# A change to a kernel

A Trainium2 kernel in Tile for eight cores. Each change is traced through the code before it is run; then its result is given, and at the end why.

## The inputs

From the reference program:

~~~python
D_MODEL = 2048
BATCH = 1
SEQ = 256
DEPTH = 2
PLE_DIM = 256
EPS = 1e-6
QBLK = 128
NEG_INF = -1e30
BIG = 1e6
NSA_HEADS = 8
NSA_KV = 2
NSA_GROUP = NSA_HEADS // NSA_KV
NSA_HD = 128
CMP_STRIDE = 16
CMP_LEN = 2 * CMP_STRIDE
SEL_LEN = 64
SEL_TOPK = 16
WIN = 512
N_BRANCH = 3
DIFF_HEADS = 8
DIFF_QK = 64
DIFF_V = 2 * DIFF_QK
A_Q = NSA_HEADS * NSA_HD
A_KV = NSA_KV * NSA_HD
A_GATE = NSA_HEADS * N_BRANCH
B_QK = DIFF_HEADS * 2 * DIFF_QK
B_V = DIFF_HEADS * DIFF_V
ATTN_IN = A_Q + 6 * A_KV + A_GATE + 2 * B_QK + B_V
MIX_OUT = A_Q + B_V
LRU_W = D_MODEL
LRU_BLOCKS = 8
LRU_BW = LRU_W // LRU_BLOCKS
CONV_W = 4
LRU_C = 8.0
D_FF = -(-8 * D_MODEL // (3 * 256)) * 256
N_ATTN = (DEPTH + 1) // 2
N_REC = DEPTH // 2
kernel_name = "hybrid_nsa_diff_rglru_trunk"
~~~

The reference program's inputs, by name, type and shape, before any split over the cores:

~~~text
x: bfloat16 [1, 256, 2048]
p: bfloat16 [2, 1, 256, 256]
g_mix: bfloat16 [2, 2048]
g_ffn: bfloat16 [2, 2048]
g_ple: bfloat16 [2, 2048]
g_final: bfloat16 [2048]
w_in_attn: bfloat16 [1, 2048, 5656]
cmp_pe_k: bfloat16 [1, 32, 128]
cmp_w1_k: bfloat16 [1, 32, 128, 128]
cmp_w2_k: bfloat16 [1, 128, 128]
cmp_pe_v: bfloat16 [1, 32, 128]
cmp_w1_v: bfloat16 [1, 32, 128, 128]
cmp_w2_v: bfloat16 [1, 128, 128]
diff_lq1: bfloat16 [1, 64]
diff_lk1: bfloat16 [1, 64]
diff_lq2: bfloat16 [1, 64]
diff_lk2: bfloat16 [1, 64]
diff_subln: bfloat16 [1, 8, 128]
w_out_attn: bfloat16 [1, 2048, 2048]
w_in_rec: bfloat16 [1, 2048, 4096]
conv_w: bfloat16 [1, 4, 2048]
conv_b: bfloat16 [1, 2048]
lru_wa: bfloat16 [1, 8, 256, 256]
lru_ba: bfloat16 [1, 2048]
lru_wx: bfloat16 [1, 8, 256, 256]
lru_bx: bfloat16 [1, 2048]
lru_lambda: bfloat16 [1, 2048]
w_out_rec: bfloat16 [1, 2048, 2048]
w_ffn_gate: bfloat16 [2, 2048, 5632]
w_ffn_up: bfloat16 [2, 2048, 5632]
w_ffn_down: bfloat16 [2, 5632, 2048]
w_ple_proj: bfloat16 [2, 256, 2048]
w_ple_gate: bfloat16 [2, 2048, 2048]
~~~

## The kernel

This version passes the check below. Parts that the changes do not touch are left out, as marked.

~~~python
import concourse.bass as bass
from concourse import mybir
A8 = ("core_a", "core_b", "hbm")
BF = mybir.dt.bfloat16
HF = mybir.dt.float16
F32 = mybir.dt.float32
I32 = mybir.dt.int32
ACT = mybir.ActivationFunctionType
ALU = mybir.AluOpType
AX = mybir.AxisListType
RG = [list(range(8))]
EPS = 1e-6
# ... lines 13 to 39 left out
def kernel(tc, ins, outs):
    nc = tc.nc
    V, S, PE, GP, SY = nc.vector, nc.scalar, nc.tensor, nc.gpsimd, nc.sync
    import contextlib
    es = contextlib.ExitStack()
    with es:
        cst = es.enter_context(tc.sbuf_pool(name="cst", bufs=1))
        wk = es.enter_context(tc.sbuf_pool(name="wk", bufs=2))
# ... lines 48 to 50 left out
        def acc():
            return pacc.tile([128, 4, 128], F32, name="acc")
        def small():
            return psm.tile([128, 128], F32, name="small")
        def trp(n, dt=BF):
            return ptr.tile([128, 8, 128], dt, name="trp" if dt == BF else "trh", tag="trp")
        pid_s = SY.partition_id()
        pid_v = V.partition_id()
        grp_v = V.snap(pid_v // 4)
        identf = cst.tile([128, 128], F32, name="identf")
        GP.memset(identf[:], 0.0)
        GP.affine_select(out=identf[:], in_=identf[:], compare_op=ALU.not_equal, fill=1.0, base=0,
                         pattern=[[-1, 128]], channel_multiplier=1)
        ident = cst.tile([128, 128], BF, name="ident")
        V.tensor_copy(ident[:], identf[:])
        identh = cst.tile([128, 128], HF, name="identh")
        V.tensor_copy(identh[:], identf[:])
        onesf = cst.tile([128, 128], F32, name="onesf")
        V.memset(onesf[:], 1.0)
        onec = cst.tile([128, 1], BF, name="onec")
        V.memset(onec[:], 1.0 / 2048.0)
        cmask = cst.tile([128, 128], BF, name="cmask")
        GP.memset(cmask[:], 0.0)
        GP.affine_select(out=cmask[:], in_=cmask[:], compare_op=ALU.is_ge, fill=NEG, base=0,
                         pattern=[[-1, 128]], channel_multiplier=1)
        kneg = cst.tile([128, 2, 15], BF, name="kneg")
        kval = cst.tile([128, 2, 15], F32, name="kval")
        GP.memset(kneg[:], 0.0)
        GP.memset(kval[:], 1.0)
# ... lines 80 to 177 stand in the diff
        for h in range(2):
# ... lines 179 to 199 stand in the diff
        SS = [[cst.tile([128, 8, 1], F32, name=f"SS{h}{i}") for i in range(6)] for h in range(2)]
        gi = [0, 0]
        def nextbuf(h):
# ... lines 203 to 209 stand in the diff
            sem_i[0] += 1
            inc = cc.remote_dma_broadcast_einops(dst, src, remote_sem=s, repeat="R p f -> S p R f")
            cc.wait_inc(s, inc, acquire=[dst])
        def alltoall(dst, src):
            s = cc.sems[sem_i[0]]
            sem_i[0] += 1
            inc = cc.remote_dma_broadcast_einops(dst, src, remote_sem=s, rearrange="R p S f -> S p R f")
            cc.wait_inc(s, inc, acquire=[dst])
        for h in range(2):
            ps = acc()
            pv = ps[:].rearrange("p a b -> p (a b)")
            for k in range(16):
                PE.matmul(pv[:, 0:195], X1[h][:, k, :], wkvg[:, k, :], start=(k == 0), stop=(k == 15))
            kvs = wk.tile([128, 195], HF, name="kvs")
            S.copy(kvs[:], pv[:, 0:195])
            gather(KV[h][:], kvs[:])
        dq = [cst.tile([128, 128], HF, name=f"dq{h}") for h in range(2)]
# ... lines 227 to 289 stand in the diff
        KT = cst.tile([128, 2, 2, 128], HF, name="KT")
        gg = [cst.tile([128, 3], F32, name=f"gg{h}") for h in range(2)]
        for h in range(2):
            kvf = KV[h][:].rearrange("p r c -> p (r c)")
            tp = trp(4, HF)
            for u in range(4):
                PE.transpose(tp[:, u, :], kvf[:, u * 128:(u + 1) * 128], identh[:])
            V.tensor_copy(rawT[:, :, h * 128:(h + 1) * 128], tp[:, 0:4, :])
            V.tensor_copy(sel[h][:], kvf[:, 512:1536].rearrange("p (u x) -> p u x", u=4)[:, :, bass.ds(grp_v * 128, 128)])
            gt = wk.tile([128, 3], F32, name="gt")
            V.tensor_copy(gt[:], kvf[:, bass.ds(pid_v * 3 + 1536, 3)])
            S.activation(gt[:], gt[:], ACT.Tanh, scale=0.5)
            V.tensor_scalar(out=gg[h][:], in0=gt[:], scalar1=0.5, scalar2=0.5, op0=ALU.mult, op1=ALU.add)
            tp = trp(2, HF)
            for u in range(2):
                PE.transpose(tp[:, u, :], sel[h][:, 2 * u, :], identh[:])
            V.tensor_copy(KT[:, :, h, :], tp[:, 0:2, :])
        xsel = cst.tile([128, 2, 2, 15, 4], HF, name="xsel")
        for kv in range(2):
            src = rawT[:, 2 * kv:2 * kv + 2, bass.ds(pid_v * 4, 240)].rearrange("p g (n s) -> p g n s", s=16)[:, :, :, 0:4]
            pe = col[:, 45 + 4 * kv:49 + 4 * kv].unsqueeze(1).broadcast_to([128, 15, 4])
            for g in range(2):
                V.tensor_tensor(out=xsel[:, kv, g], in0=src[:, g], in1=pe, op=ALU.add)
        ps = small()
# ... lines 314 to 325 left out
        V.tensor_tensor(out=zt[:], in0=z[:], in1=z[:], op=ALU.mult)
        V.tensor_scalar(out=zt[:], in0=zt[:], scalar1=0.044715, scalar2=1.0, op0=ALU.mult, op1=ALU.add)
        V.tensor_tensor(out=zt[:], in0=zt[:], in1=z[:], op=ALU.mult)
        S.activation(zt[:], zt[:], ACT.Tanh, scale=0.7978845608028654)
        gz = cst.tile([128, 2, 15], HF, name="gz")
        V.scalar_tensor_tensor(out=gz[:], in0=zt[:], scalar=1.0, in1=z[:], op0=ALU.add, op1=ALU.mult)
# ... lines 332 to 334 left out
        ps = small()
        PE.matmul(ps[:, 0:15], w2[:, 0, :], gz[:, 0, :], start=True, stop=True)
        V.tensor_scalar(out=kcT[:], in0=ps[:, 0:15], scalar1=0.5, scalar2=None, op0=ALU.mult)
        ps = small()
        PE.matmul(ps[0:15, :], gz[:, 1, :], w2[:, 1, :], start=True, stop=True)
        V.tensor_scalar(out=vc[0:15, :], in0=ps[0:15, :], scalar1=0.5, scalar2=None, op0=ALU.mult)
        Pc = cst.tile([128, 2, 128], HF, name="Pc")
        GP.memset(Pc[:], 0.0)
        for h in range(2):
            nk = 128 * (h + 1)
            mx = wk.tile([128, 3], F32, name="mx3")
            sm = wk.tile([128, 3], F32, name="sm3")
            P = wk.tile([128, 2, 256], HF, name="P")
            for c in range(2):
# ... lines 349 to 353 left out
                pf = ps[:, 0:h + 1, :].rearrange("p a b -> p (a b)")
# ... lines 355 to 359 left out
            V.reduce_max(mx[:, 2:3], ps[:, 0:15], axis=AX.X)
            sc = wk.tile([128, 15], F32, name="sc")
            V.tensor_scalar(out=sc[:], in0=ps[:, 0:15], scalar1=mx[:, 2:3], scalar2=None, op0=ALU.subtract)
            S.activation(sc[:], sc[:], ACT.Exp, accum_out=sm[:, 2:3])
            rc = wk.tile([128, 3], F32, name="rc3")
            V.reciprocal(rc[:], sm[:])
            V.tensor_tensor(out=rc[:, 0:2], in0=rc[:, 0:2], in1=gg[h][:, 1:3], op=ALU.mult)
            V.tensor_tensor(out=rc[:, 2:3], in0=rc[:, 2:3], in1=gg[h][:, 0:1], op=ALU.mult)
            for c in range(2):
                V.tensor_scalar(out=P[:, c, 0:nk], in0=P[:, c, 0:nk], scalar1=rc[:, c:c + 1], scalar2=None, op0=ALU.mult)
            V.scalar_tensor_tensor(out=Pc[:, h, 0:15], in0=sc[:], scalar=rc[:, 2:3], in1=kval[:, h, :], op0=ALU.mult, op1=ALU.mult)
            tp = trp(5, HF)
            n = 0
            for c in range(2):
                for kt in range(h + 1):
                    PE.transpose(tp[:, n, :], P[:, c, kt * 128:(kt + 1) * 128], identh[:])
                    n += 1
            PE.transpose(tp[:, n, :], Pc[:, h, :], identh[:])
            PT = wk.tile([128, 5, 128], HF, name="PT5")
            V.tensor_copy(PT[:, 0:n + 1, :], tp[:, 0:n + 1, :])
            ps = acc()
            n = 0
            for c in range(2):
                for kt in range(h + 1):
                    PE.matmul(ps[:, 0, :], sel[kt][:, 2 * c + 1, :], PT[:, n, :], start=(n == 0), stop=False)
# ... lines 385 to 391 stand in the diff
            hg = wk.tile([128, 2, 128], BF, name="hg")
            V.tensor_scalar(out=hg[:, 0, :], in0=H[h][:, 0, :], scalar1=col[:, gcol:gcol + 1], scalar2=None, op0=ALU.mult)
            S.activation(hg[:, 1, :], H[h][:, 1, :], ACT.Copy, scale=col[:, gcol + 1:gcol + 2])
            if final:
                tp = trp(2)
                for j in range(2):
                    PE.transpose(tp[:, j, :], hg[:, j, :], ident[:])
                hn = wk.tile([128, 2, 128], BF, name="hn", tag="us")
                V.tensor_copy(hn[:], tp[:, 0:2, :])
                hg = hn
            gather(buf[:], hg[:].rearrange("p a b -> p (a b)"))
            sq = wk.tile([128, 2, 128], BF, name="sq")
            S.activation(sq[:], H[h][:], ACT.Square)
            ps = small()
# ... lines 406 to 420 stand in the diff
            rb = wk.tile([128, 128], F32, name=f"rb{h}")
            bcast(y[:, 0:1], rb[:])
            return rb
        def out_proj(h, w, buf, attn):
# ... lines 425 to 431 stand in the diff
                                  start=(n == 0), stop=(n == 15))
                        n += 1
            V.tensor_tensor(out=H[h][:], in0=H[h][:], in1=ps[:, 0:2, :], op=ALU.add)
        HID = [cst.tile([128, 6, 128], BF, name=f"HID{h}") for h in range(2)]
        for h in range(2):
# ... lines 437 to 442 stand in the diff
                    for j in range(2):
# ... lines 444 to 450 stand in the diff
                ps = acc()
                if t0 < 4:
                    nt = 2
                    for t in range(2):
                        mm(ps[:, t, :], (t0 + t) * 128, (t0 + t + 1) * 128, 0)
                    for t in range(2):
                        mm(ps[:, 2 + t, :], (t0 + t) * 128, (t0 + t + 1) * 128, 1)
                    gsl, usl = ps[:, 0:2, :], ps[:, 2:4, :]
                else:
                    nt = 1
                    mm(ps[:, 0, :], 512, 640, 0)
                    mm(ps[:, 1, :], 512, 640, 1)
                    mm(ps[:, 2, :], 640, 704, None)
# ... lines 464 to 480 stand in the diff
            for b in range(4):
                ps = acc()
# ... lines 483 to 489 stand in the diff
                    V.tensor_copy(dst, src)
                else:
                    S.copy(dst, src)
            alltoall(nextbuf(h)[:], snd[:])
        def ffn_sum(h):
            ps = acc()
            pv = ps[:, 0:2, :].rearrange("p a b -> p (a b)")
            for r in range(8):
                PE.matmul(pv, ident[:], G[h][gi[h]][:, r, :], start=(r == 0), stop=(r == 7))
            V.tensor_tensor(out=H[h][:], in0=H[h][:], in1=ps[:, 0:2, :], op=ALU.add)
        PP = [[cst.tile([128, 2, 128], BF, name=f"PP{i}{h}") for h in range(2)] for i in range(2)]
        def ple_proj(i):
            for h in range(2):
                ps = acc()
                for j in range(2):
                    for d in range(2):
                        PE.matmul(ps[:, j, :], wpp[i][:, d, j * 128:(j + 1) * 128], pT[i][:, d, h, :], start=(d == 0), stop=(d == 1))
                S.activation(PP[i][h][:], ps[:, 0:2, :], ACT.Copy, scale=0.5)
        def ple(h, i, buf, rstd):
            ps = acc()
            for j in range(2):
                n = 0
                for r in range(8):
                    for jj in range(2):
                        PE.matmul(ps[:, j, :], wpg[i][:, 2 * r + jj, j * 128:(j + 1) * 128], buf[:, r, jj * 128:(jj + 1) * 128],
                                  start=(n == 0), stop=(n == 15))
                        n += 1
            rb = rbcast(h, rstd)
            zz = wk.tile([128, 2, 128], F32, name="gs")
            V.tensor_tensor(out=zz[:], in0=ps[:, 0:2, :], in1=rb[:].unsqueeze(1).broadcast_to([128, 2, 128]), op=ALU.mult)
            S.activation(zz[:], zz[:], ACT.Tanh, scale=0.5)
            V.scalar_tensor_tensor(out=zz[:], in0=zz[:], scalar=1.0, in1=PP[i][h][:], op0=ALU.add, op1=ALU.mult)
            V.tensor_tensor(out=H[h][:], in0=H[h][:], in1=zz[:], op=ALU.add)
# ... lines 523 to 525 left out
        V.tensor_scalar(out=lt[:, 2:4], in0=lt[:, 2:4], scalar1=1.0, scalar2=None, op0=ALU.add)
        S.activation(lt[:, 4:6], lt[:, 2:4], ACT.Ln)
        V.tensor_scalar(out=lt[:, 6:8], in0=col[:, 42:44], scalar1=-1.0, scalar2=0.0, op0=ALU.mult, op1=ALU.max)
        V.tensor_tensor(out=lt[:, 4:6], in0=lt[:, 4:6], in1=lt[:, 6:8], op=ALU.add)
        V.tensor_scalar(out=lt[:, 8:10], in0=lt[:, 4:6], scalar1=-4.0, scalar2=None, op0=ALU.mult)
        V.tensor_scalar(out=lt[:, 10:12], in0=lt[:, 4:6], scalar1=4.0, scalar2=None, op0=ALU.mult)
        hb = cst.tile([128, 4], F32, name="hb")
        V.tensor_scalar(out=hb[:], in0=col[:, 38:42], scalar1=0.5, scalar2=None, op0=ALU.mult)
        xb = cst.tile([128, 2, 259], F32, name="xb")
        GP.memset(xb[:, :, 0:3], 0.0)
        hs = cst.tile([128, 2, 256], F32, name="hs")
        def rec_in(h, buf, rstd):
            ps = acc()
            for g in range(2):
                for j in range(2):
                    n = 0
                    for r in range(8):
                        for jj in range(2):
                            PE.matmul(ps[:, 2 * g + j, :], wir[:, 2 * r + jj, g, j * 128:(j + 1) * 128],
                                      buf[:, r, jj * 128:(jj + 1) * 128], start=(n == 0), stop=(n == 15))
                            n += 1
            rb = rbcast(h, rstd)
            rbb = rb[:].unsqueeze(1).broadcast_to([128, 2, 128])
            t0 = 128 * h
            V.tensor_tensor(out=xb[:, :, 3 + t0:131 + t0], in0=ps[:, 0:2, :], in1=rbb, op=ALU.mult)
            tmp = cst.tile([128, 6, 2, 128], F32, name="tmp", tag="xN" if h == 0 else "wkvg")
            yb, xc, aa, a2 = (tmp[:, i] for i in range(4))
            th = tmp[:, 4:6].rearrange("p a b c -> p (a b) c")
            V.tensor_tensor(out=yb, in0=ps[:, 2:4, :], in1=rbb, op=ALU.mult)
            xcb = wk.tile([128, 2, 128], BF, name="xcb", tag="us")
            for j in range(2):
                V.tensor_scalar(out=xc[:, j, :], in0=xb[:, j, t0:t0 + 128], scalar1=col[:, 28 + j:29 + j],
                                scalar2=col[:, 36 + j:37 + j], op0=ALU.mult, op1=ALU.add)
                for w in range(1, 4):
                    V.scalar_tensor_tensor(out=xc[:, j, :], in0=xb[:, j, t0 + w:t0 + w + 128],
                                           scalar=col[:, 28 + 2 * w + j:29 + 2 * w + j], in1=xc[:, j, :],
                                           op0=ALU.mult, op1=ALU.add)
            S.copy(xcb[:], xc)
            gp = acc()
            for w in range(2):
                for j in range(2):
                    for d in range(2):
# ... lines 568 to 574 stand in the diff
            V.tensor_tensor(out=a2, in0=aa, in1=aa, op=ALU.mult)
            V.scalar_tensor_tensor(out=a2, in0=a2, scalar=1.0, in1=th[:, 0:2, :], op0=ALU.add, op1=ALU.mult)
            S.activation(a2, a2, ACT.Sqrt, scale=0.25)
            V.scalar_tensor_tensor(out=xc, in0=th[:, 2:4, :], scalar=1.0, in1=xc, op0=ALU.add, op1=ALU.mult)
            V.tensor_tensor(out=xc, in0=xc, in1=a2, op=ALU.mult)
            ro = wk.tile([128, 2, 128], BF, name="ro", tag="sl")
# ... lines 581 to 631 stand in the diff
~~~

## The check

Each version is built for the chip and then run in the instruction-level simulator with its race detector on. The run must end, and the outputs must be finite and agree with the reference within bounds. A version can fail by a data race, a semaphore race, a deadlock, NaN or inf, wrong values, a read of memory that it has not written, or a refusal by the build. The simulator fills memory that was never written with NaN and refuses most reads of bytes that still belong to an earlier tile. Tile gives a tile its slot at its first write; tiles of one tag take their slots in the order in which the code first writes them, while other ready work may be reordered; a deadlock over slots is found when the kernel is built.

## Change 1, to the kernel above

~~~diff
--- before.py
+++ after.py
@@ -80,98 +80,105 @@
         for t, fill in ((kneg, NEG), (kval, 0.0)):
             GP.affine_select(out=t[:], in_=t[:], compare_op=ALU.is_ge, fill=fill, base=-31,
                              pattern=[[128, 2], [-16, 15]], channel_multiplier=1)
+        issued = []
+        SYNC = mybir.DependencyInfo(mybir.DependencyClass.Sync, mybir.DependencyReason.DATA)
+        def ld(out, in_, ahead=2):
+            d = SY.dma_start(out=out, in_=in_)
+            if len(issued) >= ahead:
+                tc.add_manual_dep(d.ins, issued[-ahead], SYNC, reason="pace")
+            issued.append(d.ins.name)
+        def kview(ap):
+            return ap.rearrange("(k p) f -> p k f", p=128)
         xN = cst.tile([128, 2, 2048], BF, name="xN", tag="xN")
         xv = ins["x"][0].rearrange("(h p) d -> p h d", p=128)
-        for h in range(2):
-            SY.dma_start(out=xN[:, h, :], in_=xv[:, h, :])
+        win = kview(ins["w_in_attn"][0])
+        wkvg = cst.tile([128, 16, 195], BF, name="wkvg", tag="wkvg")
+        for h in range(2):
+            ld(xN[:, h, :], xv[:, h, :], 9)
+        gm = cst.tile([16, 128], BF, name="gm")
+        S.dma_start(out=gm[:], in_=ins["g_mix"][0].rearrange("(j p) -> j p", p=128))
+        for b in range(2):
+            ld(wkvg[:, 8 * b:8 * b + 8, :], win[:, 8 * b:8 * b + 8, bass.ds(pid_s * 195 + 1024, 195)], 9)
         st = cst.tile([64, 128], BF, name="st")
         GP.memset(st[:], 0.0)
-        def stage_rows(r0, n, src, eng=S):
+        def stage_rows(r0, n, src, eng):
             eng.dma_start(out=st[r0:r0 + n, :], in_=src)
-        stage_rows(0, 16, ins["g_mix"][0].rearrange("(j p) -> j p", p=128))
-        stage_rows(18, 4, ins["g_ffn"].rearrange("i (j p) -> (i j) p", p=128))
-        stage_rows(22, 4, ins["g_ple"].rearrange("i (j p) -> (i j) p", p=128))
-        stage_rows(26, 2, ins["g_final"].rearrange("(j p) -> j p", p=128))
-        stage_rows(28, 8, ins["conv_w"][0].rearrange("w (j p) -> (w j) p", p=128))
+        stage_rows(45, 4, ins["cmp_pe_k"][0], S)
+        stage_rows(49, 4, ins["cmp_pe_v"][0], S)
+        stage_rows(44, 1, ins["diff_subln"][0], S)
+        stage_rows(18, 4, ins["g_ffn"].rearrange("i (j p) -> (i j) p", p=128), S)
+        stage_rows(22, 4, ins["g_ple"].rearrange("i (j p) -> (i j) p", p=128), GP)
+        stage_rows(26, 2, ins["g_final"].rearrange("(j p) -> j p", p=128), GP)
+        stage_rows(28, 8, ins["conv_w"][0].rearrange("w (j p) -> (w j) p", p=128), GP)
         for r0, nm in ((36, "conv_b"), (38, "lru_ba"), (40, "lru_bx"), (42, "lru_lambda")):
-            stage_rows(r0, 2, ins[nm][0].rearrange("(j p) -> j p", p=128))
-        stage_rows(44, 1, ins["diff_subln"][0])
-        stage_rows(45, 4, ins["cmp_pe_k"][0])
-        stage_rows(49, 4, ins["cmp_pe_v"][0])
+            stage_rows(r0, 2, ins[nm][0].rearrange("(j p) -> j p", p=128), GP)
         lq = cst.tile([128, 4, 64], BF, name="lq")
         for i, nm in enumerate(("diff_lq1", "diff_lk1", "diff_lq2", "diff_lk2")):
             S.dma_start(out=lq[:, i, :], in_=ins[nm][0].partition_broadcast(128))
-        win = ins["w_in_attn"][0].rearrange("(k p) f -> p k f", p=128)
-        wkvg = cst.tile([128, 16, 195], BF, name="wkvg", tag="wkvg")
-        SY.dma_start(out=wkvg[:], in_=win[:, :, bass.ds(pid_s * 195 + 1024, 195)])
         xs = cst.tile([128, 2, 256], BF, name="xs")
         wqq = cst.tile([128, 4, 16, 128], BF, name="wqq", tag="wqq")
         for i, off in enumerate((2584, 3608, 4632, 0)):
-            SY.dma_start(out=wqq[:, i], in_=win[:, :, bass.ds(pid_s * 128 + off, 128)])
-        SY.dma_start(out=xs[:], in_=xv[:, :, bass.ds(pid_s * 256, 256)])
-        SY.dma_start(out=st[16:18, :], in_=ins["g_mix"][1, bass.ds(pid_s * 256, 256)].rearrange("(j p) -> j p", p=128))
+            for b in range(2):
+                ld(wqq[:, i, 8 * b:8 * b + 8], win[:, 8 * b:8 * b + 8, bass.ds(pid_s * 128 + off, 128)])
         w1 = cst.tile([128, 2, 4, 128], BF, name="w1")
         w2 = cst.tile([128, 2, 128], BF, name="w2")
         for i, s_ in enumerate(("k", "v")):
-            SY.dma_start(out=w1[:, i], in_=ins["cmp_w1_" + s_][0].rearrange("l d e -> d l e"))
-            SY.dma_start(out=w2[:, i], in_=ins["cmp_w2_" + s_][0])
-        pN = cst.tile([128, 2, 2, 256], BF, name="pN")
-        SY.dma_start(out=pN[:], in_=ins["p"][:, 0].rearrange("i (h p) d -> p i h d", p=128))
+            ld(w1[:, i], ins["cmp_w1_" + s_][0].rearrange("l d e -> d l e"), 3)
+            ld(w2[:, i], ins["cmp_w2_" + s_][0], 3)
+        ld(st[16:18, :], ins["g_mix"][1, bass.ds(pid_s * 256, 256)].rearrange("(j p) -> j p", p=128), 3)
+        ld(xs[:], xv[:, :, bass.ds(pid_s * 256, 256)], 3)
         wo = [cst.tile([128, 16, 256], BF, name="wo0", tag="wo"), None]
-        wgu = cst.tile([128, 16, 2, 704], BF, name="wgu")
+        for b in (1, 0):
+            ld(wo[0][:, 8 * b:8 * b + 8], kview(ins["w_out_attn"][0])[:, 8 * b:8 * b + 8])
+        CW = (256, 256, 192)
+        wgu = [None, None, None]
+        wd = [None] * 4
         wgt = cst.tile([128, 16, 2, 64], BF, name="wgt")
-        wd = cst.tile([128, 6, 2048], BF, name="wd")
-        GP.memset(wd[0:64, 5, :], 0.0)
+        def load_gu(i):
+            for c in range(3):
+                wgu[c] = cst.tile([128, 16, 2, CW[c]], BF, name=f"wgu{c}_{i}", tag=f"wgu{c}")
+                for gu, nm in enumerate(("w_ffn_gate", "w_ffn_up")):
+                    src = kview(ins[nm][i])
+                    for b in range(2):
+                        ld(wgu[c][:, 8 * b:8 * b + 8, gu, :], src[:, 8 * b:8 * b + 8, 256 * c:256 * c + CW[c]])
+        def load_dn(i):
+            dn = ins["w_ffn_down"][i]
+            for b in range(4):
+                wd[b] = cst.tile([128, 6, 512], BF, name=f"wd{b}_{i}", tag=f"wd{b}")
+                if i == 0:
+                    GP.memset(wd[b][0:64, 5, :], 0.0)
+                ld(wd[b][:, 0:5, :], dn[0:640, 512 * b:512 * b + 512].rearrange("(k p) f -> p k f", p=128))
+                ld(wd[b][64:128, 5, :], dn[640:704, 512 * b:512 * b + 512], 3)
         wpg = [None, None]
         wpp = [cst.tile([128, 2, 256], BF, name=f"wpp{i}") for i in range(2)]
         wax = cst.tile([128, 2, 2, 256], BF, name="wax")
-        def kview(ap):
-            return ap.rearrange("(k p) f -> p k f", p=128)
-        def load_ffn(i):
-            for k in range(0, 16, 4):
-                for gu, nm in enumerate(("w_ffn_gate", "w_ffn_up")):
-                    SY.dma_start(out=wgu[:, k:k + 4, gu, :], in_=kview(ins[nm][i])[:, k:k + 4, :])
-                GP.tensor_copy(wgt[:, k:k + 4], wgu[:, k:k + 4, :, 640:704])
-            dn = ins["w_ffn_down"][i]
-            for k in range(5):
-                SY.dma_start(out=wd[:, k, :], in_=dn[k * 128:(k + 1) * 128, :])
-            SY.dma_start(out=wd[64:128, 5, :], in_=dn[640:704, :])
+        pN = cst.tile([128, 2, 2, 256], BF, name="pN")
         def load_ple(i):
-            SY.dma_start(out=wpp[i][:], in_=kview(ins["w_ple_proj"][i]))
-            SY.dma_start(out=wpg[i][:], in_=kview(ins["w_ple_gate"][i]))
-        SY.dma_start(out=wo[0][:], in_=kview(ins["w_out_attn"][0]))
-        load_ffn(0)
-        def newton(x, n, np_=128):
-            t = wk.tile([128, n], I32, name=f"nw_t{n}")
-            y = wk.tile([128, n], F32, name=f"nw_y{n}")
-            q = wk.tile([128, n], F32, name=f"nw_q{n}")
-            V.tensor_scalar(out=t[:], in0=x.bitcast(I32), scalar1=1, scalar2=None, op0=ALU.logical_shift_right)
-            V.tensor_scalar(out=y[:].bitcast(I32), in0=t[:], scalar1=-1.0, scalar2=1597463007.0, op0=ALU.mult, op1=ALU.add)
-            for _ in range(3):
-                V.tensor_tensor(out=q[:], in0=y[:], in1=y[:], op=ALU.mult)
-                V.scalar_tensor_tensor(out=q[:], in0=q[:], scalar=-0.5, in1=x, op0=ALU.mult, op1=ALU.mult)
-                V.scalar_tensor_tensor(out=y[:], in0=q[:], scalar=1.5, in1=y[:], op0=ALU.add, op1=ALU.mult)
+            wpg[i] = cst.tile([128, 16, 256], BF, name=f"wpg{i}", tag="wpg")
+            ld(wpp[i][:], kview(ins["w_ple_proj"][i]))
+            for b in range(2):
+                ld(wpg[i][:, 8 * b:8 * b + 8], kview(ins["w_ple_gate"][i])[:, 8 * b:8 * b + 8])
+        load_gu(0)
+        load_dn(0)
+        ld(pN[:], ins["p"][:, 0].rearrange("i (h p) d -> p i h d", p=128))
+        def newton(x):
+            y = wk.tile([128, 1], F32, name="nw_y")
+            q = wk.tile([128, 1], F32, name="nw_q")
+            V.tensor_scalar(out=y[:].bitcast(I32), in0=x.bitcast(I32), scalar1=-0.5, scalar2=1597463007.0, op0=ALU.mult, op1=ALU.add)
+            for c in (-3.0, -12.0):
+                V.scalar_tensor_tensor(out=q[:], in0=y[:], scalar=y[:, 0:1], in1=x, op0=ALU.mult, op1=ALU.mult)
+                V.scalar_tensor_tensor(out=y[:], in0=q[:], scalar=c, in1=y[:], op0=ALU.add, op1=ALU.mult)
             return y
         def bcast(col, out):
             dg = wk.tile([128, 128], F32, name="dg")
-            V.tensor_scalar(out=dg[:], in0=identf[:], scalar1=col, scalar2=None, op0=ALU.mult)
+            V.tensor_scalar(out=dg[:], in0=identf[:], scalar1=col, scalar2=0.0625, op0=ALU.mult, op1=ALU.mult)
             ps = small()
             PE.matmul(ps[:], onesf[:], dg[:], start=True, stop=True)
             V.tensor_copy(out, ps[:])
-        stp = trp(1)
-        PE.transpose(stp[:, 0, 0:64], st[:], ident[0:64, 0:64])
-        col = cst.tile([128, 64], F32, name="col")
-        V.tensor_copy(col[:], stp[:, 0, 0:64])
-        subl = cst.tile([128, 1], F32, name="subl")
-        V.tensor_scalar(out=subl[:], in0=col[:, 44:45], scalar1=0.8, scalar2=None, op0=ALU.mult)
-        lm = cst.tile([128, 8], F32, name="lm")
-        for i in range(2):
-            lj = wk.tile([128, 64], F32, name="lj")
-            V.tensor_tensor(out=lj[:], in0=lq[:, 2 * i, :], in1=lq[:, 2 * i + 1, :], op=ALU.mult)
-            V.reduce_sum(lm[:, i:i + 1], lj[:], axis=AX.X)
-        S.activation(lm[:, 2:4], lm[:, 0:2], ACT.Exp)
-        V.tensor_tensor(out=lm[:, 4:5], in0=lm[:, 3:4], in1=lm[:, 2:3], op=ALU.subtract)
-        V.tensor_scalar(out=lm[:, 5:6], in0=lm[:, 4:5], scalar1=-0.2, scalar2=None, op0=ALU.add)
+        gmp = trp(1)
+        PE.transpose(gmp[:, 0, 0:16], gm[:], ident[0:16, 0:16])
+        gmc = cst.tile([128, 16], F32, name="gmc")
+        V.tensor_copy(gmc[:], gmp[:, 0, 0:16])
         jk = cst.tile([128, 2, 2048], HF, name="jk", tag="wpg")
         ssx = cst.tile([128, 2], F32, name="ssx")
         X1 = [cst.tile([128, 16, 128], HF, name=f"X1{h}", tag=f"X1{h}") for h in range(2)]
@@ -179,21 +186,18 @@
             S.activation(jk[:, h, :], xN[:, h, :], ACT.Square, accum_out=ssx[:, h:h + 1])
             vx = wk.tile([128, 1], F32, name="vx")
             V.tensor_scalar(out=vx[:], in0=ssx[:, h:h + 1], scalar1=1.0 / 2048, scalar2=EPS, op0=ALU.mult, op1=ALU.add)
-            y = newton(vx[:], 1)
-            V.tensor_scalar(out=jk[:, h, :], in0=xN[:, h, :], scalar1=y[:, 0:1], scalar2=None, op0=ALU.mult)
+            y = newton(vx[:])
+            ys = wk.tile([128, 1], F32, name="ys")
+            V.tensor_scalar(out=ys[:], in0=y[:], scalar1=0.0625, scalar2=None, op0=ALU.mult)
+            V.tensor_scalar(out=jk[:, h, 0:1024], in0=xN[:, h, 0:1024], scalar1=ys[:, 0:1], scalar2=None, op0=ALU.mult)
+            S.activation(jk[:, h, 1024:2048], xN[:, h, 1024:2048], ACT.Copy, scale=ys[:, 0:1])
             for b in range(2):
                 tp = trp(8, HF)
                 for k in range(8):
                     kk = b * 8 + k
                     PE.transpose(tp[:, k, :], jk[:, h, kk * 128:(kk + 1) * 128], identh[:])
                 V.tensor_tensor(out=X1[h][:, b * 8:b * 8 + 8, :], in0=tp[:],
-                                in1=col[:, b * 8:b * 8 + 8].unsqueeze(2).broadcast_to([128, 8, 128]), op=ALU.mult)
-        H = [cst.tile([128, 2, 128], F32, name=f"H{h}") for h in range(2)]
-        for h in range(2):
-            tp = trp(2)
-            for j in range(2):
-                PE.transpose(tp[:, j, :], xs[:, h, j * 128:(j + 1) * 128], ident[:])
-            V.tensor_copy(H[h][:], tp[:, 0:2, :])
+                                in1=gmc[:, b * 8:b * 8 + 8].unsqueeze(2).broadcast_to([128, 8, 128]), op=ALU.mult)
         G = [[cst.tile([128, 8, 256], BF, name=f"G{h}{i}") for i in range(2)] for h in range(2)]
         KV = [cst.tile([128, 8, 195], HF, name=f"KV{h}") for h in range(2)]
         ZR = cst.tile([128, 8, 60], F32, name="ZR")
@@ -203,7 +207,7 @@
             gi[h] ^= 1
             return G[h][gi[h]]
         allb = [KV[0], KV[1], ZR] + G[0] + G[1] + SS[0] + SS[1]
-        cc = es.enter_context(tc.collective(replica_groups=RG, shared_outs=[t[:] for t in allb], sems=40))
+        cc = es.enter_context(tc.collective(replica_groups=RG, shared_outs=[t[:] for t in allb], sems=44))
         sem_i = [0]
         def gather(dst, src):
             s = cc.sems[sem_i[0]]
@@ -227,63 +231,36 @@
         qa = [cst.tile([128, 128], HF, name=f"qa{h}") for h in range(2)]
         dk = cst.tile([128, 2, 128], HF, name="dk")
         dv = cst.tile([128, 2, 128], HF, name="dv")
-        for h in range(2):
-            ps = acc()
-            for i in range(4):
+        pq = [acc() for h in range(2)]
+        for i in range(4):
+            for h in range(2):
+                ps = pq[h]
                 for k in range(16):
                     a, b = (X1[h][:, k, :], wqq[:, i, k, :]) if i == 2 else (wqq[:, i, k, :], X1[h][:, k, :])
                     PE.matmul(ps[:, i, :], a, b, start=(k == 0), stop=(k == 15))
-            V.tensor_scalar(out=dq[h][:], in0=ps[:, 0, :], scalar1=0.125, scalar2=None, op0=ALU.mult)
-            V.tensor_copy(dk[:, h, :], ps[:, 1, :])
-            S.copy(dv[:, h, :], ps[:, 2, :])
-            S.activation(qa[h][:], ps[:, 3, :], ACT.Copy, scale=128.0 ** -0.5)
-        pT = [cst.tile([128, 2, 2, 128], BF, name=f"pT{i}") for i in range(2)]
+                if i == 0:
+                    V.tensor_scalar(out=dq[h][:], in0=ps[:, 0, :], scalar1=0.125, scalar2=None, op0=ALU.mult)
+                elif i == 1:
+                    V.tensor_copy(dk[:, h, :], ps[:, 1, :])
+                elif i == 2:
+                    S.copy(dv[:, h, :], ps[:, 2, :])
+                else:
+                    S.activation(qa[h][:], ps[:, 3, :], ACT.Copy, scale=128.0 ** -0.5)
+        OS = [cst.tile([128, 2, 128], BF, name=f"OS{h}") for h in range(2)]
+        stp = trp(1)
+        PE.transpose(stp[:, 0, 0:64], st[:], ident[0:64, 0:64])
+        col = cst.tile([128, 64], F32, name="col")
+        V.tensor_copy(col[:], stp[:, 0, 0:64])
+        subl = cst.tile([128, 1], F32, name="subl")
+        V.tensor_scalar(out=subl[:], in0=col[:, 44:45], scalar1=0.8 / 16, scalar2=None, op0=ALU.mult)
+        lm = cst.tile([128, 8], F32, name="lm")
         for i in range(2):
-            tp = trp(4)
-            for h in range(2):
-                for d in range(2):
-                    PE.transpose(tp[:, d * 2 + h, :], pN[:, i, h, d * 128:(d + 1) * 128], ident[:])
-            V.tensor_copy(pT[i][:].rearrange("p d h t -> p (d h) t"), tp[:, 0:4, :])
-        OS = [cst.tile([128, 2, 128], BF, name=f"OS{h}") for h in range(2)]
-        for h in range(2):
-            nk = 128 * (h + 1)
-            mx = wk.tile([128, 2], F32, name="mx")
-            sm = wk.tile([128, 2], F32, name="sm")
-            P = wk.tile([128, 2, 256], HF, name="P")
-            for c in range(2):
-                ps = acc()
-                r = slice(64 * c, 64 * c + 64)
-                for kt in range(h + 1):
-                    PE.matmul(ps[:, kt, :], dq[h][r, :], dk[r, kt, :], start=True, stop=(kt < h))
-                    if kt == h:
-                        PE.matmul(ps[:, kt, :], ident[:], cmask[:], start=False, stop=True)
-                pf = ps[:, 0:h + 1, :].rearrange("p a b -> p (a b)")
-                V.reduce_max(mx[:, c:c + 1], pf, axis=AX.X, negate=True)
-                S.activation(P[:, c, 0:nk], pf, ACT.Exp, bias=mx[:, c:c + 1], accum_out=sm[:, c:c + 1])
-            rc = wk.tile([128, 2], F32, name="rc")
-            V.reciprocal(rc[:], sm[:])
-            V.tensor_tensor(out=rc[:, 1:2], in0=rc[:, 1:2], in1=lm[:, 5:6], op=ALU.mult)
-            V.tensor_scalar(out=P[:, 1, 0:nk], in0=P[:, 1, 0:nk], scalar1=rc[:, 1:2], scalar2=None, op0=ALU.mult)
-            V.scalar_tensor_tensor(out=P[:, 0, 0:nk], in0=P[:, 0, 0:nk], scalar=rc[:, 0:1], in1=P[:, 1, 0:nk],
-                                   op0=ALU.mult, op1=ALU.add)
-            tp = trp(2, HF)
-            for kt in range(h + 1):
-                PE.transpose(tp[:, kt, :], P[:, 0, kt * 128:(kt + 1) * 128], identh[:])
-            PT = wk.tile([128, 5, 128], HF, name="PT5")
-            V.tensor_copy(PT[:, 0:h + 1, :], tp[:, 0:h + 1, :])
-            ps = acc()
-            for kt in range(h + 1):
-                PE.matmul(ps[:, 0, :], PT[:, kt, :], dv[:, kt, :], start=(kt == 0), stop=(kt == h))
-            oj = wk.tile([128, 128], F32, name="oj", tag="ts")
-            so = wk.tile([128, 1], F32, name="so")
-            S.activation(oj[:], ps[:, 0, :], ACT.Square, accum_out=so[:])
-            V.tensor_scalar(out=so[:], in0=so[:], scalar1=1.0 / 128, scalar2=EPS, op0=ALU.mult, op1=ALU.add)
-            y = newton(so[:], 1)
-            ob = wk.tile([128, 128], BF, name="ob")
-            V.tensor_scalar(out=ob[:], in0=ps[:, 0, :], scalar1=y[:, 0:1], scalar2=None, op0=ALU.mult)
-            tp = trp(1)
-            PE.transpose(tp[:, 0, :], ob[:], ident[:])
-            V.tensor_scalar(out=OS[h][:, 1, :], in0=tp[:, 0, :], scalar1=subl[:, 0:1], scalar2=None, op0=ALU.mult)
+            lj = wk.tile([128, 64], F32, name="lj")
+            V.tensor_tensor(out=lj[:], in0=lq[:, 2 * i, :], in1=lq[:, 2 * i + 1, :], op=ALU.mult)
+            V.reduce_sum(lm[:, i:i + 1], lj[:], axis=AX.X)
+        S.activation(lm[:, 2:4], lm[:, 0:2], ACT.Exp)
+        V.tensor_tensor(out=lm[:, 4:5], in0=lm[:, 3:4], in1=lm[:, 2:3], op=ALU.subtract)
+        V.tensor_scalar(out=lm[:, 5:6], in0=lm[:, 4:5], scalar1=-0.2, scalar2=None, op0=ALU.add)
         rawT = cst.tile([128, 4, 272], HF, name="rawT")
         GP.memset(rawT[:, :, 256:272], 0.0)
         sel = [cst.tile([128, 4, 128], HF, name=f"sel{h}") for h in range(2)]
@@ -385,7 +362,60 @@
                     n += 1
             PE.matmul(ps[:, 0, :], vc[:], PT[:, n, :], start=False, stop=True)
             S.copy(OS[h][:, 0, :], ps[:, 0, :])
-            gather(nextbuf(h)[:], OS[h][:].rearrange("p a b -> p (a b)"))
+            gather(nextbuf(h)[:, :, 0:128], OS[h][:, 0, :])
+        for h in range(2):
+            nk = 128 * (h + 1)
+            mx = wk.tile([128, 2], F32, name="mx")
+            sm = wk.tile([128, 2], F32, name="sm")
+            P = wk.tile([128, 2, 256], HF, name="P")
+            for c in range(2):
+                ps = acc()
+                r = slice(64 * c, 64 * c + 64)
+                for kt in range(h + 1):
+                    PE.matmul(ps[:, kt, :], dq[h][r, :], dk[r, kt, :], start=True, stop=(kt < h))
+                    if kt == h:
+                        PE.matmul(ps[:, kt, :], ident[:], cmask[:], start=False, stop=True)
+                pf = ps[:, 0:h + 1, :].rearrange("p a b -> p (a b)")
+                V.reduce_max(mx[:, c:c + 1], pf, axis=AX.X, negate=True)
+                S.activation(P[:, c, 0:nk], pf, ACT.Exp, bias=mx[:, c:c + 1], accum_out=sm[:, c:c + 1])
+            rc = wk.tile([128, 2], F32, name="rc")
+            V.reciprocal(rc[:], sm[:])
+            V.tensor_tensor(out=rc[:, 1:2], in0=rc[:, 1:2], in1=lm[:, 5:6], op=ALU.mult)
+            V.tensor_scalar(out=P[:, 1, 0:nk], in0=P[:, 1, 0:nk], scalar1=rc[:, 1:2], scalar2=None, op0=ALU.mult)
+            V.scalar_tensor_tensor(out=P[:, 0, 0:nk], in0=P[:, 0, 0:nk], scalar=rc[:, 0:1], in1=P[:, 1, 0:nk],
+                                   op0=ALU.mult, op1=ALU.add)
+            tp = trp(2, HF)
+            for kt in range(h + 1):
+                PE.transpose(tp[:, kt, :], P[:, 0, kt * 128:(kt + 1) * 128], identh[:])
+            PT = wk.tile([128, 5, 128], HF, name="PT5")
+            V.tensor_copy(PT[:, 0:h + 1, :], tp[:, 0:h + 1, :])
+            ps = acc()
+            for kt in range(h + 1):
+                PE.matmul(ps[:, 0, :], PT[:, kt, :], dv[:, kt, :], start=(kt == 0), stop=(kt == h))
+            oj = wk.tile([128, 128], F32, name="oj", tag="ts")
+            so = wk.tile([128, 1], F32, name="so")
+            S.activation(oj[:], ps[:, 0, :], ACT.Square, accum_out=so[:])
+            V.tensor_scalar(out=so[:], in0=so[:], scalar1=1.0 / 128, scalar2=EPS, op0=ALU.mult, op1=ALU.add)
+            y = newton(so[:])
+            ob = wk.tile([128, 128], BF, name="ob")
+            V.tensor_scalar(out=ob[:], in0=ps[:, 0, :], scalar1=y[:, 0:1], scalar2=None, op0=ALU.mult)
+            tp = trp(1)
+            PE.transpose(tp[:, 0, :], ob[:], ident[:])
+            V.tensor_scalar(out=OS[h][:, 1, :], in0=tp[:, 0, :], scalar1=subl[:, 0:1], scalar2=None, op0=ALU.mult)
+            gather(G[h][1][:, :, 128:256], OS[h][:, 1, :])
+        H = [cst.tile([128, 2, 128], F32, name=f"H{h}") for h in range(2)]
+        for h in range(2):
+            tp = trp(2)
+            for j in range(2):
+                PE.transpose(tp[:, j, :], xs[:, h, j * 128:(j + 1) * 128], ident[:])
+            V.tensor_copy(H[h][:], tp[:, 0:2, :])
+        pT = [cst.tile([128, 2, 2, 128], BF, name=f"pT{i}") for i in range(2)]
+        for i in range(2):
+            tp = trp(4)
+            for h in range(2):
+                for d in range(2):
+                    PE.transpose(tp[:, d * 2 + h, :], pN[:, i, h, d * 128:(d + 1) * 128], ident[:])
+            V.tensor_copy(pT[i][:].rearrange("p d h t -> p (d h) t"), tp[:, 0:4, :])
         ssi = [0, 0]
         def publish(h, gcol, final=False):
             buf = nextbuf(h)
@@ -406,15 +436,14 @@
             for j in range(2):
                 PE.matmul(ps[:, 0:1], sq[:, j, :], onec[:], start=(j == 0), stop=(j == 1))
             ssend = wk.tile([128, 1], F32, name="ssend")
-            V.tensor_copy(ssend[:], ps[:, 0:1])
+            V.tensor_scalar(out=ssend[:], in0=ps[:, 0:1], scalar1=EPS / 8, scalar2=None, op0=ALU.add)
             sb = SS[h][ssi[h]]
             ssi[h] += 1
             gather(sb[:], ssend[:])
             def rstd():
                 vx = wk.tile([128, 1], F32, name="vx")
                 V.reduce_sum(vx[:], sb[:].rearrange("p r o -> p (r o)"), axis=AX.X)
-                V.tensor_scalar(out=vx[:], in0=vx[:], scalar1=EPS, scalar2=None, op0=ALU.add)
-                return newton(vx[:], 1)
+                return newton(vx[:])
             return rstd
         def rbcast(h, rstd):
             y = rstd()
@@ -425,7 +454,7 @@
             ps = acc()
             for j in range(2):
                 n = 0
-                for jj in range(2):
+                for jj in (1, 0) if attn else (0, 1):
                     for r in range(8):
                         kt = (jj * 8 + r) if attn else (2 * r + jj)
                         PE.matmul(ps[:, j, :], w[:, kt, j * 128:(j + 1) * 128], buf[:, r, jj * 128:(jj + 1) * 128],
@@ -437,6 +466,9 @@
             GP.memset(HID[h][0:64, 5, :], 0.0)
         def ffn_in(h, buf, rstd):
             rb = rbcast(h, rstd)
+            if h == 0:
+                for k in range(0, 16, 4):
+                    V.tensor_copy(wgt[:, k:k + 4], wgu[2][:, k:k + 4, :, 128:192])
             def mm(out, lo, hi, gu):
                 n = 0
                 for r in range(8):
@@ -444,7 +476,7 @@
                         if gu is None:
                             w = wgt[:, 2 * r + j].rearrange("p g f -> p (g f)")
                         else:
-                            w = wgu[:, 2 * r + j, gu, lo:hi]
+                            w = wgu[lo // 256][:, 2 * r + j, gu, lo % 256:lo % 256 + 128]
                         PE.matmul(out, w, buf[:, r, j * 128:(j + 1) * 128], start=(n == 0), stop=(n == 15))
                         n += 1
             for t0 in (0, 2, 4):
@@ -464,17 +496,21 @@
                     gsl, usl = ps[:, 0:1, :], ps[:, 1:2, :]
                 rbb = rb[:].unsqueeze(1).broadcast_to([128, nt, 128])
                 gs = wk.tile([128, 2, 128], F32, name="gs")
+                th = wk.tile([128, 2, 128], F32, name="th")
                 us = wk.tile([128, 2, 128], BF, name="us")
                 sl = wk.tile([128, 2, 128], BF, name="sl")
                 V.tensor_tensor(out=gs[:, 0:nt], in0=gsl, in1=rbb, op=ALU.mult)
-                S.activation(sl[:, 0:nt], gs[:, 0:nt], ACT.Silu)
-                V.tensor_tensor(out=us[:, 0:nt], in0=usl, in1=rbb, op=ALU.mult)
+                S.activation(th[:, 0:nt], gs[:, 0:nt], ACT.Tanh, scale=0.5)
+                V.scalar_tensor_tensor(out=us[:, 0:nt], in0=usl, scalar=0.5, in1=rbb, op0=ALU.mult, op1=ALU.mult)
+                V.scalar_tensor_tensor(out=sl[:, 0:nt], in0=th[:, 0:nt], scalar=1.0, in1=gs[:, 0:nt], op0=ALU.add, op1=ALU.mult)
                 V.tensor_tensor(out=HID[h][:, t0:t0 + nt, :], in0=us[:, 0:nt], in1=sl[:, 0:nt], op=ALU.mult)
                 if t0 == 4:
                     ts = wk.tile([128, 128], F32, name="ts")
-                    tl = wk.tile([128, 128], BF, name="tl")
+                    tl = wk.tile([128, 128], F32, name="tl")
                     V.tensor_tensor(out=ts[:], in0=ps[:, 2, :], in1=rb[:], op=ALU.mult)
-                    S.activation(tl[64:128, :], ts[0:64, :], ACT.Silu)
+                    S.activation(tl[0:64, :], ts[0:64, :], ACT.Tanh, scale=0.5)
+                    V.scalar_tensor_tensor(out=ts[0:64, :], in0=tl[0:64, :], scalar=1.0, in1=ts[0:64, :], op0=ALU.add, op1=ALU.mult)
+                    S.activation(tl[64:128, :], ts[0:64, :], ACT.Copy, scale=0.5)
                     V.tensor_tensor(out=HID[h][64:128, 5, :], in0=ts[64:128, :], in1=tl[64:128, :], op=ALU.mult)
         def ffn_down(h):
             snd = cst.tile([128, 8, 256], BF, name="snd", tag=f"X1{h}")
@@ -483,7 +519,7 @@
                 for m in range(4):
                     mt = 4 * b + m
                     for k in range(6):
-                        PE.matmul(ps[:, m, :], wd[:, k, mt * 128:(mt + 1) * 128], HID[h][:, k, :], start=(k == 0), stop=(k == 5))
+                        PE.matmul(ps[:, m, :], wd[b][:, k, m * 128:(m + 1) * 128], HID[h][:, k, :], start=(k == 0), stop=(k == 5))
                 dst = snd[:, 2 * b:2 * b + 2, :].rearrange("p s f -> p (s f)")
                 src = ps[:].rearrange("p a b -> p (a b)")
                 if b % 2 == 0:
@@ -568,7 +604,12 @@
                         PE.matmul(gp[:, 2 * w + j, :], wax[:, w, d, j * 128:(j + 1) * 128], xcb[:, d, :], start=(d == 0), stop=(d == 1))
             for q in range(4):
                 S.activation(th[:, q, :], gp[:, q, :], ACT.Tanh, scale=0.5, bias=hb[:, q:q + 1])
-            S.activation(yb, yb, ACT.Gelu_apprx_tanh)
+            gl = wk.tile([128, 2, 128], F32, name="gs")
+            V.tensor_tensor(out=gl[:], in0=yb, in1=yb, op=ALU.mult)
+            V.tensor_scalar(out=gl[:], in0=gl[:], scalar1=0.044715, scalar2=1.0, op0=ALU.mult, op1=ALU.add)
+            V.tensor_tensor(out=gl[:], in0=gl[:], in1=yb, op=ALU.mult)
+            S.activation(gl[:], gl[:], ACT.Tanh, scale=0.7978845608028654)
+            V.scalar_tensor_tensor(out=yb, in0=gl[:], scalar=1.0, in1=yb, op0=ALU.add, op1=ALU.mult)
             for j in range(2):
                 S.activation(aa[:, j, :], th[:, j, :], ACT.Exp, scale=lt[:, 8 + j:9 + j], bias=lt[:, 8 + j:9 + j])
                 S.activation(th[:, j, :], th[:, j, :], ACT.Tanh, scale=lt[:, 10 + j:11 + j], bias=lt[:, 10 + j:11 + j])
@@ -581,51 +622,59 @@
             for j in range(2):
                 init = 0.0 if h == 0 else hs[:, j, t0 - 1:t0]
                 V.tensor_tensor_scan(hs[:, j, t0:t0 + 128], aa[:, j, :], xc[:, j, :], init, ALU.mult, ALU.add)
-            V.tensor_tensor(out=ro[:], in0=hs[:, :, t0:t0 + 128], in1=yb, op=ALU.mult)
+            V.scalar_tensor_tensor(out=ro[:], in0=hs[:, :, t0:t0 + 128], scalar=0.5, in1=yb, op0=ALU.mult, op1=ALU.mult)
             gather(nextbuf(h)[:], ro[:].rearrange("p a b -> p (a b)"))
+        load_ple(0)
         wir = cst.tile([128, 16, 2, 256], BF, name="wir", tag="wqq")
         wrv = kview(ins["w_in_rec"][0])
         for g in range(2):
-            SY.dma_start(out=wir[:, :, g, :], in_=wrv[:, :, bass.ds(pid_s * 256 + 2048 * g, 256)])
-        SY.dma_start(out=wax[:, 0], in_=kview(ins["lru_wa"][0, 0]))
-        SY.dma_start(out=wax[:, 1], in_=kview(ins["lru_wx"][0, 0]))
+            for b in range(2):
+                ld(wir[:, 8 * b:8 * b + 8, g, :], wrv[:, 8 * b:8 * b + 8, bass.ds(pid_s * 256 + 2048 * g, 256)])
+        ld(wax[:, 0], kview(ins["lru_wa"][0, 0]))
+        ld(wax[:, 1], kview(ins["lru_wx"][0, 0]))
         HH = (0, 1)
+        rs_ = [None, None]
+        with tc.high_priority():
+            for h in HH:
+                out_proj(h, wo[0], G[h][1], True)
+                rs_[h] = publish(h, 18)
         for i in range(2):
             for h in HH:
-                out_proj(h, wo[i], G[h][gi[h]], i == 0)
+                ffn_in(h, G[h][gi[h]], rs_[h])
+                ffn_down(h)
+                if i == 0 and h == 0:
+                    ple_proj(0)
             if i == 0:
                 wo[1] = cst.tile([128, 16, 256], BF, name="wo1", tag="wo")
-                SY.dma_start(out=wo[1][:], in_=kview(ins["w_out_rec"][0]))
-            rs_ = [publish(h, 18 + 2 * i) for h in HH]
+                for b in range(2):
+                    ld(wo[1][:, 8 * b:8 * b + 8], kview(ins["w_out_rec"][0])[:, 8 * b:8 * b + 8])
+                load_gu(1)
+                load_dn(1)
+            with tc.high_priority():
+                for h in HH:
+                    ffn_sum(h)
+                    y = publish(h, 22 + 2 * i)
+                    ple(h, i, G[h][gi[h]], y)
+                    if i == 0:
+                        y = publish(h, 16)
+                        rec_in(h, G[h][gi[h]], y)
+                        out_proj(h, wo[1], G[h][gi[h]], False)
+                        rs_[h] = publish(h, 20)
+                    else:
+                        y = publish(h, 26, final=True)()
+                        fo = cst.tile([128, 2048], BF, name="fo", tag=f"X1{h}")
+                        src = G[h][gi[h]][:].rearrange("p r f -> p (r f)")
+                        ov = outs[0][0].rearrange("(h p) d -> p h d", p=128)
+                        for q in range(2):
+                            c = slice(1024 * q, 1024 * q + 1024)
+                            if q == 0:
+                                V.tensor_scalar(out=fo[:, c], in0=src[:, c], scalar1=y[:, 0:1], scalar2=0.0625, op0=ALU.mult, op1=ALU.mult)
+                                SY.dma_start(out=ov[:, h, c], in_=fo[:, c])
+                            else:
+                                ys = wk.tile([128, 1], F32, name="ys")
+                                V.tensor_scalar(out=ys[:], in0=y[:], scalar1=0.0625, scalar2=None, op0=ALU.mult)
+                                S.activation(fo[:, c], src[:, c], ACT.Copy, scale=ys[:, 0:1])
+                                S.dma_start(out=ov[:, h, c], in_=fo[:, c])
             if i == 0:
-                wpg[0] = cst.tile([128, 16, 256], BF, name="wpg0", tag="wpg")
-                load_ple(0)
-                ple_proj(0)
-            for h in HH:
-                ffn_in(h, G[h][gi[h]], rs_[h])
-            for h in HH:
-                ffn_down(h)
-            if i == 0:
-                load_ffn(1)
-            rs_ = []
-            for h in HH:
-                ffn_sum(h)
-                rs_.append(publish(h, 22 + 2 * i))
-            for h in HH:
-                ple(h, i, G[h][gi[h]], rs_[h])
-            if i == 0:
-                wpg[1] = cst.tile([128, 16, 256], BF, name="wpg1", tag="wpg")
                 load_ple(1)
                 ple_proj(1)
-                rs_ = [publish(h, 16) for h in HH]
-                for h in HH:
-                    rec_in(h, G[h][gi[h]], rs_[h])
-            else:
-                rs_ = [publish(h, 26, final=True) for h in HH]
-                ov = outs[0][0].rearrange("(h p) d -> p h d", p=128)
-                for h in HH:
-                    y = rs_[h]()
-                    fo = cst.tile([128, 2048], BF, name="fo", tag=f"X1{h}")
-                    src = G[h][gi[h]][:].rearrange("p r f -> p (r f)")
-                    V.tensor_scalar(out=fo[:], in0=src, scalar1=y[:, 0:1], scalar2=None, op0=ALU.mult)
-                    SY.dma_start(out=ov[:, h, :], in_=fo[:])
~~~

### Trace

1. The diff, hunk by hunk.
 - Loads: `ld` paces SP DMAs with `add_manual_dep`. New tiles are `gm`, `wgu[c]` (tags `wgu0`..`wgu2`) and `wd[b]` (tags `wd0`..`wd3`). `wpg` now comes from `load_ple`, and some staging moves to GP.
 - `newton` is rewritten; `bcast` gains 0.0625; `gmc` replaces `col` for the first norm.
 - X1: a `ys` scale, with the work split between V and S.
 - Semaphores go from 40 to 44.
 - Projections use `pq`, two accumulators at once. The differential attention moves after the compressed part, and each half of OS is gathered alone.
 - `H` and `pT` move later.
 - `publish` folds EPS/8. `out_proj` attention order becomes (1, 0).
 - `ffn_in`: tanh form, `wgt` copied by V. `ffn_down`: `wd[b]`.
 - `rec_in`: the gelu is written out.
 - The main loop is reordered, and the final output is split by halves.

2. Is the new `newton` right? The seed is y = 1597463007 − 0.5·bits(x). Trip one, c = −3: q = y²x and y1 = (q − 3)y = −2·n1, where n1 = y(1.5 − 0.5y²x). Trip two, c = −12: q = 4·n1²·x and y2 = (4·n1²x − 12)(−2·n1) = 16·n2. The result is 16 times the rsqrt. A 3.4% seed error becomes about 0.17%, then about 5e-6. Every printed user divides by 16: `ys` uses 0.0625, `bcast` uses 0.0625, `subl` uses `0.8 / 16`, and the final halves use 0.0625. It closes.

3. EPS: each core sends its sum plus `EPS / 8`, and `reduce_sum` over 8 ranks gives EPS once. Closed by `scalar1=EPS / 8`.

4. Silu: `sl` = (tanh(g/2)+1)·g and `us` = 0.5·u, whose product is silu(g)·u. Tail: `ts[0:64]` becomes (t+1)g, the copy to `tl[64:128]` halves it, and the product uses `ts[64:128]`, the up part. Gelu: `yb` becomes (t+1)·y, and `ro` multiplies by 0.5. All three agree with the replaced functions.

5. Gathers: does the second half land in the same buffer? The printed tail `gi[h] ^= 1; return G[h][gi[h]]` starts from 0, so the first gather takes `G[h][1]`, columns 0:128. The second names `G[h][1][:, :, 128:256]`, and `out_proj` reads `G[h][1]`. The column halves are disjoint, and each gather has its own semaphore. With jj = 1, `kt = 8 + r` pairs with columns 128:256, the differential half, as in the old order. Consistent.

6. Semaphore count: KV 2, attention 4, publishes 12 at two each for 24, alltoall 4, recurrent gather 2. That is 36, plus the `ZR` gather in left-out lines. 44 holds this comfortably. SS per h: publishes 18, 22, 16, 20, 24, 26 make six, and six buffers exist.

7. Moved reads. `col` is created before the `pe` and `lt` reads. Rows 0 to 15 of `st` are no longer staged, but the memset fills them and `gmc` serves the norm. Row 16:18 comes by `ld`. `H` and `pT` precede `out_proj` and `ple_proj`. `wpg[0]` and `wpp[0]` are loaded by `load_ple(0)` before `ple_proj(0)`. No missing name appears.

8. Does pacing make a cycle? Each edge that `ld` adds is to a name already in `issued`, so edges go backwards only. `load_gu(1)` and `load_dn(1)` are written after both h passes of `ffn_in` and `ffn_down`, so the old tiles' readers come earlier. `load_ple(1)` follows both `ple(h, 0, ...)`. `wir` waits for the reads of `wqq`, all earlier. The two `pq` accumulators need two slots; the pool's `bufs` stands in left-out lines, so nothing rests on it.

9. `wgu` indices: lo = 128 gives `wgu[0]` columns 128:256; lo = 256 gives `wgu[1]` 0:128; lo = 384 gives `wgu[1]` 128:256; lo = 512 gives `wgu[2]` 0:128. The tail is `wgu[2]` 128:192, width 192. `load_gu` fills 8 + 8 k rows, both gate and up, for three chunks on each call. Every byte read is written in both layers.

10. `wd[b]`, layer 0: shape [128, 6, 512]. `ld(wd[b][:, 0:5, :], ...)` writes k = 0..4 on all partitions. `ld(wd[b][64:128, 5, :], ...)` writes the upper half of k = 5. `GP.memset(wd[b][0:64, 5, :], 0.0)` writes the lower half. The tile is complete. `ffn_down` reads `wd[b][:, k, m * 128:(m + 1) * 128]` for k = 0..5 on all 128 partitions, which is covered.

11. `wd[b]`, layer 1: does the zeroed half carry over? `load_dn(1)` calls `cst.tile(..., name=f"wd{b}_{i}", tag=f"wd{b}")` anew, so `wd0_1`..`wd3_1` are new tiles in the one slot of each tag. The memset is under `if i == 0:` and does not run. The two loads write k = 0..4 and partitions 64:128 of k = 5. Partitions 0:64 of k = 5, 512 bf16 or 1024 bytes each, get no write under the new names. The old kernel had one `wd` tile for both layers, so a single memset sufficed there; that no longer holds.

12. Is that region read? In `ffn_down` at i = 1, b = 0, m = 0, k = 5, the stationary operand is `wd[0][:, 5, 0:128]`, all 128 partitions. `HID[h][0:64, 5, :]` is zero, but the matmul still reads the weights there. Those bytes last belonged to `wd0_0`; the simulator refuses a plain matmul's read of bytes still belonging to an earlier tile. The numbers would have been zeros, but ownership is what is checked. Every schedule meets it, for all four b and both h.

13. Remaining places. `wo[1]` and `wpg[1]` are rebound and fully loaded in halves 0:8 and 8:16. `wir` fills both g and both halves. `fo` halves are written before their DMAs. `th` adds 2 KiB and `tl` 512 bytes, small beside the removed `nw_t` and unknown total. PSUM readers of `pq` share a bank with PE writes on other slices; Tile serializes same-bank accesses of two engines, and each accumulation closes before the next start, so clearing a bank's bits, as the Trainium skill's PSUM page describes, harms no open group.

14. Weighing: arithmetic, gather halves and load order hold up. The certain fault is the layer-1 read of the unwritten half of `wd[b]` slice 5, met at the first `ffn_down` of i = 1. A space or slot refusal is only possible through unseen lines. The forecast is a refused read of another tile's bytes.

Verdict before the run: it reads memory that it has not written, or goes out of bounds (chance of passing: 5 in 100).

### Result

The version read memory that it had not written, or went out of bounds.

~~~text
concourse.bass_interp.WorkerFailure: Worker process crashed during simulation: 2 (exit code 1), 6 (exit code 1), 7 (exit code 1)
Worker 2 raised RuntimeError: Attempt to read data for sbuf tensor wd0_1_1632 (id: 197) accessed memory that's potentially conflicting with
- wd0_0_206 (line 147, id: 32)
(The other workers' errors are in this exception's `raised`, and on stderr.)
~~~

## Trying a fix

Step 11 found this fault and step 12 its read. The message's `wd0_1_1632` is the tile of `load_dn(1)` for b = 0, and `wd0_0_206` is the layer-0 tile of tag `wd0`. `GP.memset(wd[b][0:64, 5, :], 0.0)` under `if i == 0:` leaves the new tile's half unwritten; each of the four tags needs that write again.

~~~diff
--- before.py
+++ after.py
@@ -146,6 +146,5 @@
             for b in range(4):
                 wd[b] = cst.tile([128, 6, 512], BF, name=f"wd{b}_{i}", tag=f"wd{b}")
-                if i == 0:
-                    GP.memset(wd[b][0:64, 5, :], 0.0)
+                GP.memset(wd[b][0:64, 5, :], 0.0)
                 ld(wd[b][:, 0:5, :], dn[0:640, 512 * b:512 * b + 512].rearrange("(k p) f -> p k f", p=128))
                 ld(wd[b][64:128, 5, :], dn[640:704, 512 * b:512 * b + 512], 3)
~~~

Each `wd[b]` of both layers is now written whole: the memset fills partitions 0:64 of k = 5, the two loads the rest. The memset becomes the first write of the layer-1 tile and waits for the layer-0 `ffn_down` reads, all written earlier, so no cycle appears. No bytes are added. The risk left is a fault that this one hid, in the split gathers, the reuse of G buffers, or the accuracy of `newton`. Chance of passing: 77 in 100.

The patched version passed the check.

The run confirms that the write restored for the layer-1 tiles is all this version lacked to pass; the patched version was not run on a chip. The patch removes the refused read and keeps every part of the change. By the code it changes no value that the kernel reads, so it satisfies the check's rule of ownership and mends no wrong result that a chip would give. Its price is four more Pool fills, each waiting for the old tile's reads, and in that slot they rewrite zeros already there. No other printed place needs mending.

## Why change 1 failed

The deciding rule is in the check's text: most reads of bytes that still belong to an earlier tile are refused, and this matmul's read of its weights is one of them. A new tile in the same slot inherits no written bytes, whatever they hold. Before the change, one `wd` served both layers, so its single zero fill stayed valid. By the code a chip would find those old zeros in the slot, multiplied by the zeroed `HID[h][0:64, 5, :]`; the values would not change (not run on a chip).

The trace in hindsight. The forecast was right, and step 11 decided it; step 12 followed the read to `ffn_down`. One clause of step 13 is false: the removed `nw_t` held one int32, 4 bytes per partition in each of two buffers, so the 2 KiB of `th` and 512 bytes of `tl` are not small beside it; the verdict did not rest on this. The counts hold on recounting: 36 gathers and all-to-alls printed, six SS buffers per h, 1024 unwritten bytes per partition. Step 6 leaves the `ZR` gather and step 8 the slots for `pq` to left-out lines. The patched version passes with those parts unchanged, so the space, slot and pacing doubts are settled for the build and simulator, and the values agree within the check's bounds.

To carry over. When one tile reused across layers becomes a fresh tile of the same tag per layer, list every byte that was filled once, such as a zeroed padding half, and check that each new tile writes it before a full-width read.
